# A change to a kernel

A Trainium2 kernel in Tile. Each change is traced through the code before it is run; then its result is given, and at the end why.

## The inputs

From the reference program:

~~~python
D_MODEL = 1024
BATCH = 1
SEQ = 512
DEPTH = 2
DEC_BATCH = 8
DEC_SEQ = 8
PAST_LEN = 4096
PAGE_SIZE = 128
N_AB_LAYERS = (DEPTH + 1) // 2
N_CD_LAYERS = DEPTH // 2
PLE_DIM = 256
D_FF = 4 * D_MODEL
CHUNK = 64
EPS = 1e-6
NEG = -1e30
A_HEADS = 4
A_DH = D_MODEL // (2 * A_HEADS)
A_W = A_HEADS * A_DH
CONV_W = 4
B_HEADS = 4
B_DH = D_MODEL // (2 * B_HEADS)
B_W = B_HEADS * B_DH
ROPE_BASE = 10000.0
C_HEADS = 4
C_DK = 128
C_DV = D_MODEL // (2 * C_HEADS)
C_KW = C_HEADS * C_DK
C_W = C_HEADS * C_DV
D_W = D_MODEL - C_W
D_GROUP = 16
D_GROUPS = D_W // D_GROUP
D_STATE = 64
AB_COLS = 4 * A_W + 2 * A_HEADS + 4 * B_W
CD_COLS = 2 * C_KW + 2 * C_W + D_W
kernel_name = 'hybrid_mlstm_retnet_hgrn2_s5_step'
_first_inputs = setup_inputs
_narrow_inputs = setup_inputs
~~~

The reference program's inputs, by name, type and shape:

~~~text
x_prompt: float32 [1, 512, 1024]
x_sample: float32 [8, 8, 1024]
state_mlstm_conv: float32 [1, 8, 3, 1024]
state_mlstm_C: float32 [1, 8, 4, 128, 128]
state_mlstm_n: float32 [1, 8, 4, 128]
state_mlstm_m: float32 [1, 8, 4]
state_ret: float32 [1, 8, 4, 128, 128]
state_hgrn: float32 [1, 8, 4, 128, 128]
state_s5_re: float32 [1, 8, 32, 64]
state_s5_im: float32 [1, 8, 32, 64]
p_prompt: float32 [2, 1, 512, 256]
p_sample: float32 [2, 8, 8, 256]
norm_mix: float32 [2, 1024]
norm_ff: float32 [2, 1024]
norm_ple: float32 [2, 1024]
norm_final: float32 [1024]
w_in_ab: float32 [1, 1024, 4104]
b_gate_ab: float32 [1, 8]
conv_w_ab: float32 [1, 4, 1024]
conv_b_ab: float32 [1, 1024]
gn_a: float32 [1, 512]
w_out_ab: float32 [1, 1024, 1024]
w_in_cd: float32 [1, 1024, 2560]
lb_logits: float32 [2, 512]
gn_c: float32 [1, 512]
s5_A_re: float32 [1, 32, 64]
s5_A_im: float32 [1, 32, 64]
s5_log_dt: float32 [1, 32]
s5_B_re: float32 [1, 32, 64, 16]
s5_B_im: float32 [1, 32, 64, 16]
s5_C_re: float32 [1, 32, 16, 64]
s5_C_im: float32 [1, 32, 16, 64]
s5_D: float32 [1, 512]
w_glu: float32 [1, 512, 512]
b_glu: float32 [1, 512]
w_out_cd: float32 [1, 1024, 1024]
w_ff1: float32 [2, 1024, 4096]
w_ff2: float32 [2, 4096, 1024]
w_ple_proj: float32 [2, 256, 1024]
w_ple_gate: float32 [2, 1024, 1024]
~~~

## The kernel

This version passes the check below. Parts that the changes do not touch are left out, as marked.

~~~python
import math
from contextlib import ExitStack, contextmanager
import numpy as np
import concourse.bass as bass
import concourse.tile as tile
from concourse import mybir
F32 = mybir.dt.float32
F32R = mybir.dt.float32r
AF = mybir.ActivationFunctionType
ALU = mybir.AluOpType
AX = mybir.AxisListType
PSUM = bass.MemoryType.PSUM
P = 128
NP = 512
NS = 64
NT = NP + NS
HALF = NT // 2
NB = 8
D = 1024
KD = 8
EPS = 1e-6
NEG = -1e30
ISQ = 128.0 ** -0.5
TT = [(0, 128), (128, 128), (256, 128), (384, 128), (512, 64)]
SEB, SGB, EB = 5,3,5
LOP = "fqig"
MAGIC = 12582912.0
def vec_layout():
    cols, n = {}, 0
    for name, w in (("mix0", 8), ("ff0", 8), ("ple0", 8), ("mix1", 8), ("ff1", 8), ("ple1", 8),
                    ("final", 8), ("gna", 4), ("cw", 32), ("cb", 8), ("gnc", 4), ("lb0", 4),
                    ("lb1", 4), ("bglu", 4)):
        cols[name] = (n, n + w)
        n += w
    return cols, n
VC, NV = vec_layout()
def c0_layout():
    cols, n = {}, 0
    for name, w in (("ident", 128), ("qmask", 128), ("vmask", 8), ("m01", NT), ("negp", 128), ("negs", 64),
                    ("sel", 512), ("cos", NT), ("sin", NT), ("rdec", 512), ("rdecs", 256),
                    ("rint", 512), ("rints", 256), ("rkd", 4), ("rkds", 4)):
        cols[name] = (n, n + w)
        n += w
    return cols, n
C0, NC0 = c0_layout()
NCC = C0["negp"][0]
NCA = C0["cos"][0]
def const0():
    c = np.zeros((P, NC0), np.float32)
    def put(name, a):
        lo, hi = C0[name]
        a = np.asarray(a, np.float32)
        c[:a.shape[0], lo:hi] = a.reshape(a.shape[0], -1)
    i = np.arange(P)
    put("ident", np.eye(P))
    put("negp", np.where(i[:, None] <= i[None, :], 0.0, NEG))
    s = np.arange(NS)
    same = (s[:, None] // 8 == s[None, :] // 8) & (s[:, None] <= s[None, :])
    put("negs", np.where(same, 0.0, NEG))
    qm = np.zeros((NB, NS), np.float32)
    qm[s // 8, s] = 1.0
    put("qmask", np.broadcast_to(qm[:4, :32].reshape(1, -1), (P, 128)))
    put("vmask", qm.T)
    sel = np.zeros((36, 4, P), np.float32)
    for h in range(4):
        sel[h, h] = 1.0
        sel[32 + h, h] = 1.0
    put("sel", sel)
    m = np.ones(NT, np.float32)
    m[0:NP:128] = 0.0
    m[NP::8] = 0.0
    put("m01", np.broadcast_to(m, (P, NT)))
    f = np.float32
    inv = (f(10000.0) ** (-np.arange(64, dtype=f) / f(64))).astype(f)
    pos = np.concatenate([np.arange(NP), 4096 + (np.arange(NS) % 8)]).astype(f)
    ang = (pos[None, :] * inv[:, None]).astype(f).astype(np.float64)
    co, si = np.cos(ang), np.sin(ang)
    put("cos", np.concatenate([co, co], 0))
    put("sin", np.concatenate([si, -si], 0))
    lg = np.log1p(-np.exp2(-5.0 - np.arange(4))).astype(np.float64)
    rel = i[None, :] - i[:, None]
    put("rdec", np.stack([np.where(rel >= 0, np.exp(np.maximum(rel, 0) * g), 0.0) * ISQ for g in lg], 1))
    rs = s[None, :] - s[:, None]
    put("rdecs", np.stack([np.where(same, np.exp(np.maximum(rs, 0) * g), 0.0) * ISQ for g in lg], 1))
    put("rint", np.broadcast_to(np.stack([np.exp((i + 1.0) * g) for g in lg])[None], (P, 4, P)))
    put("rints", np.broadcast_to(np.stack([np.exp((s % 8 + 1.0) * g) for g in lg])[None], (P, 4, NS)))
    put("rkd", np.stack([np.exp((127.0 - i) * g) * ISQ for g in lg], 1))
    put("rkds", np.stack([np.exp((7.0 - s % 8) * g) * ISQ for g in lg], 1))
    return c
def level_masks():
    i = np.arange(P)
    lev = []
    for b in (32, 16, 8, 4, 2, 1):
        m = (i[:, None] // (2 * b) == i[None, :] // (2 * b)) & (i[:, None] % (2 * b) < b)
        lev.append(m[:, i % (2 * b) >= b])
    lev.append(np.eye(P))
    return np.concatenate(lev, 1).astype(np.float32)
NLEV = 6 * 64 + P
RDEC = [(float(np.exp(128 * g)), float(np.exp(8 * g))) for g in np.log1p(-np.exp2(-5.0 - np.arange(4)))]
class Weights:
    def __init__(self):
        self.parts = []
    def add(self, *key):
        self.parts.append(key)
        return len(self.parts) - 1
AB = dict(q=0, k=512, v=1024, o=1536, i=2048, f=2052, rq=2056, rk=2568, rv=3080, rg=3592)
CD = dict(q=0, f=512, i=1024, g=1536, u=2048)
# ... lines 108 to 117 left out
        _, name, layer, c0, k0 = key
# ... lines 119 to 121 left out
        _, name, layer, c0, k0 = key
# ... lines 123 to 128 left out
        _, name, layer, c0, k0 = key
# ... lines 130 to 132 left out
class K:
    def __init__(self, ctx, tc, A, units):
        self.ctx, self.tc, self.nc, self.A, self.units = ctx, tc, tc.nc, A, units
        nc = self.nc
        e = ctx.enter_context
        self.cp = e(tc.tile_pool(name="cp", bufs=1))
        self.rp = e(tc.tile_pool(name="rp", bufs=1))
        self.xp = e(tc.tile_pool(name="xp", bufs=8))
        self.wp = e(tc.tile_pool(name="wp", bufs=2))
        self.np_ = e(tc.tile_pool(name="np", bufs=2))
        self.nn = 0
        self.vec = self.cp.tile([P, NV], F32, name="vec")
        nc.scalar.dma_start(self.vec, A["vec"])
        self.one = self.cp.tile([P, 1], F32, name="one")
        nc.vector.memset(self.one, 1.0)
        self.ones = self.cp.tile([P, P], F32R, name="ones")
        nc.vector.memset(self.ones.bitcast(F32), 1.0)
        self.eps = self.cp.tile([P, 1], F32, name="eps")
        nc.vector.memset(self.eps, EPS)
        nc.scalar.preload_act_table_set("natural_log_exp_and_others")
        self.cc = self.cp.tile([P, NCC], F32, name="cc")
        g = lambda n: self.cc[:, C0[n][0]:C0[n][1]]
        self.ident, self.qmask, self.vmask, self.m01 = g("ident"), g("qmask"), g("vmask")[:NS], g("m01")
        self.lb = self.cp.tile([P, 4], F32, name="lb")
        self.lbB = self.cp.tile([P, 4], F32, name="lbB")
        self.gnh = self.cp.tile([P, 4], F32, name="gnh")
        self.bh = self.cp.tile([P, 4], F32, name="bh")
        self.lev = self.cp.tile([P, NLEV], mybir.dt.uint8, name="lev")
        dp = e(tc.tile_pool(name="dp", bufs=1, space=bass.MemoryType.DRAM))
        dram = lambda n, w: [dp.tile([P, w], F32, name=f"{n}{i}") for i in range(4)]
        self.Ed, self.Gd, self.Td = dram("Ed", 1024), dram("Gd", 1152), dram("Td", 1024)
        self.sud, self.yd = dram("sud", NT), dram("yd", NT)
        self.prd = [dp.tile([P, NT], F32, name=f"prd{i}") for i in range(8)]
        self.Rd = dram("Rd", 3 * 512)
        self.PR = self.rp.tile([P, 32], F32, name="s5PR")
        self.PI = self.rp.tile([P, 32], F32, name="s5PI")
        self.h = [self.rp.tile([P, NT], F32, name=f"h{k}") for k in range(KD)]
    @contextmanager
    def psum(self, nb):
        with self.tc.tile_pool(name="pb", bufs=nb, space=PSUM) as self.pb:
            with self.tc.tile_pool(name="pm", bufs=8 - 2 * nb, space=PSUM) as self.pm:
                yield
    def v(self, name, j):
        return self.vec[:, VC[name][0] + j:VC[name][0] + j + 1]
    lo_pool = False
    def fetch(self, *key):
        i = self.units.add(*key)
        raw = self.wp.tile([P, 8 * P], F32, name=f"wr{i}", tag="wr")
        self.nc.sync.dma_start(raw, self.A["w"][i])
        return raw
    def parts(self, raw, pool=None):
        nc = self.nc
        pool = pool or self.wp
        hi = pool.tile([P, 8 * P], F32R, name="wh", tag="wh")
        lo = pool.tile([P, 8 * P], F32R, name="wl", tag="wl")
        nc.scalar.copy(hi, raw)
        (nc.gpsimd if self.lo_pool else nc.vector).tensor_tensor(lo, raw, hi.bitcast(F32), ALU.subtract)
        return hi.rearrange("p (k n) -> p k n", k=8), lo.rearrange("p (k n) -> p k n", k=8)
    def unit(self, *key, pool=None):
        return self.parts(self.fetch(*key), pool)
    def mm3(self, ps, wh, wl, xh, xl, first, last, halves=(0, 1), bank=None):
        mm = self.nc.tensor.matmul
        for a, b in ((wh, xh), (wh, xl), (wl, xh)):
            for j in halves:
                mm(ps[:, j if bank is None else bank, :HALF], a, b[:, j * HALF:(j + 1) * HALF],
                   start=first and a is wh and b is xh, stop=last and a is wl)
    def bulk(self):
        return self.pb.tile([P, 2, 512], F32, name="pb", tag="pb")
    def cols(self, w, xs, klist=range(8)):
        ps = self.bulk()
        ks = list(klist)
        for i, k in enumerate(ks):
            self.mm3(ps, w[0][:, k], w[1][:, k], xs[i][0], xs[i][1], i == 0, i == len(ks) - 1)
        return ps
    @staticmethod
    def pv(ps):
        return ps[:, :, :HALF]
    @staticmethod
    def sv(t):
        return t.rearrange("p (a b) -> p a b", a=2)
    def split(self, src, scale=None, pool=None):
        pool = pool or self.xp
        hi = pool.tile([P, NT], F32R, name="xh", tag="xh")
        lo = pool.tile([P, NT], F32R, name="xl", tag="xl")
        self.split_into(hi, lo, src, scale)
        return hi, lo
    def split_into(self, hi, lo, src, scale=None):
        nc = self.nc
        if scale is None:
            nc.scalar.copy(hi, src)
            nc.vector.tensor_tensor(lo, src, hi.bitcast(F32), ALU.subtract)
        else:
            nc.scalar.mul(hi, src, scale)
            nc.vector.scalar_tensor_tensor(lo, src, scale, hi.bitcast(F32), ALU.mult, ALU.subtract)
    def newton(self, r, m, t):
        nc = self.nc
        nc.vector.tensor_tensor(t, r, r, ALU.mult)
        nc.vector.scalar_tensor_tensor(t, t, -0.5, m, ALU.mult, ALU.mult)
        return nc.vector.scalar_tensor_tensor(r, t, 1.5, r, ALU.add, ALU.mult)
    def newton_sum(self, r, ps, t):
        nc = self.nc
        nc.vector.tensor_tensor(t, r, r, ALU.mult)
        nc.vector.scalar_tensor_tensor(t, t, -0.5 / D, ps, ALU.mult, ALU.mult)
        return nc.vector.scalar_tensor_tensor(r, t, 1.5, r, ALU.add, ALU.mult)
    def rsqrt(self, r, m, t):
        nc = self.nc
        I32 = mybir.dt.int32
        nc.vector.tensor_scalar(t.bitcast(I32), m.bitcast(I32), 1, None, ALU.logical_shift_right)
        nc.vector.tensor_scalar(r.bitcast(I32), t.bitcast(I32), -1.0, float(0x5f3759df), ALU.mult, ALU.add)
        for _ in range(3):
            ins = self.newton(r, m, t)
        return ins
    def norm(self, g, first=None, dve=False, tables=True):
        nc = self.nc
        xs = []
        r = self.np_.tile([P, NT], F32, name="r", tag="r", bufs=1)
        acc = [self.np_.tile([P, NT], F32, name="sqa", tag="sqa") for _ in range(2)]
        for k in range(KD):
# ... lines 251 to 254 left out
            else:
                t = self.np_.tile([P, NT], F32, name="sq", tag="sq")
# ... lines 257 to 259 left out
        def stat():
            if not done:
                done.append(1)
                if tables:
                    with self.tc.high_priority(400):
                        make()
                else:
                    make()
            return r
        def make():
            tt, stt = nc.vector.tensor_tensor, nc.vector.scalar_tensor_tensor
            hi, lo = (self.np_.tile([P, NT], F32R, name=f"sq{i}", tag="sq") for i in "hl")
# ... lines 272 to 288 left out
    def load(self):
        nc = self.nc
        with self.tc.tile_pool(name="lp", bufs=2) as lp:
# ... lines 292 to 301 left out
            for n2 in range(2):
                for n in range(4):
                    ps = self.cols(ws[n2], self.xple, (2 * n, 2 * n + 1))
                    o = lp.tile([P, NT], F32, name="po", tag="po", bufs=3)
# ... lines 306 to 310 left out
    def embed_in(self, l, pool, eng, xp=None):
        self.xple, ts = [], []
        for k in range(2):
            t = pool.tile([P, NT], F32, name="pin", tag="fu")
            eng.dma_start(t, self.A["pT"][l, k])
            ts.append(t)
        self.xple += [self.split(t, pool=xp or pool) for t in ts]
        return ts
    def finish(self, n0, gate, pt):
        nc = self.nc
        tt, stt = nc.vector.tensor_tensor, nc.vector.scalar_tensor_tensor
        ones = pt.tile([P, P], F32, name="ones", tag="ones", bufs=1)
        nc.vector.memset(ones, 1.0)
        acc = self.np_.tile([P, NT], F32, name="sqa", tag="sqa")
        for k in range(n0):
            if k == 0:
                nc.scalar.activation(acc, self.h[k], AF.Square)
            else:
                t = self.np_.tile([P, NT], F32, name="sq", tag="sq")
# ... lines 330 to 332 left out
        for j in range(2):
            s = slice(j * HALF, (j + 1) * HALF)
            pst = self.pmt()[:, :HALF]
            for n in range(n0, KD):
                last = gate(n, j)
                t = self.np_.tile([P, NT], F32, name="sq", tag="sq")[:, :HALF]
# ... lines 339 to 343 left out
            q, r = (pt.tile([P, HALF], F32, name=f"f{i}", tag=f"f{i}") for i in range(2))
# ... lines 345 to 352 left out
    def ff(self, l, hooks={}):
        nc = self.nc
        xs, r = self.norm(f"ff{l}")
        with self.tc.tile_pool(name=f"ff{l}", bufs=12) as up, self.tc.tile_pool(name=f"fa{l}", bufs=3) as ap:
            for b in range(4):
                us = []
                for n in range(8):
# ... lines 360 to 363 left out
                    u = ap.tile([P, NT], F32, name="fu", tag="fu")
                    nc.vector.scalar_tensor_tensor(self.sv(u), self.pv(ps), 0.0, self.sv(r()), ALU.max, ALU.mult)
                    nc.scalar.activation(u, u, AF.Square)
                    hi = up.tile([P, NT], F32R, name="uh", tag="uh")
                    lo = up.tile([P, NT], F32R, name="ul", tag="ul")
# ... lines 369 to 378 left out
    def ple(self, l, xq=None):
        nc = self.nc
        with self.tc.tile_pool(name=f"pl{l}", bufs=1) as pp, self.tc.tile_pool(name=f"pt{l}", bufs=2) as pt:
            prj = []
            if l == 0:
                for n in range(8):
                    o = pp.tile([P, NT], F32, name=f"prj{n}")
                    nc.sync.dma_start(o, self.prd[n])
                    prj.append(o)
            for n2 in range(2 if l else 0):
                w = self.unit("col2", "w_ple_proj", l, n2 * 512, 0)
                for n in range(4):
                    ps = self.cols(w, self.xple, (2 * n, 2 * n + 1))
                    o = pp.tile([P, NT], F32, name=f"prj{n2 * 4 + n}")
# ... lines 393 to 395 left out
            for n in range(8 if l == 0 else 4):
                w = self.unit("col", "w_ple_gate", l, n * P, 0)
                ps = self.cols(w, xs)
                z = pt.tile([P, NT], F32, name="z", tag="z")
# ... lines 400 to 405 left out
            with self.tc.tile_pool(name="wf", bufs=4) as wf:
                ws = [self.unit("col", "w_ple_gate", l, n * P, 0, pool=wf) for n in range(4, 8)]
                banks = {}
                def gate(n, j):
# ... lines 410 to 416 left out
                    z = pt.tile([P, NT], F32, name="z", tag="z")[:, :HALF]
# ... lines 418 to 423 left out
    def out_proj(self, name, k0, xs):
        nc = self.nc
        for n2 in range(4):
            w = self.unit("col4", name, 0, n2 * 256, k0)
            for n in range(2):
                ps = self.cols(w, xs, range(4 * n, 4 * n + 4))
                i = n2 * 2 + n
                nc.vector.tensor_tensor(self.sv(self.h[i]), self.sv(self.h[i]), self.pv(ps), ALU.add)
    def pmt(self):
        return self.pm.tile([P, 512], F32, name="pm", tag="pm")
    def transposes(self, src, n=P):
        nc = self.nc
        a, b = self.pmt(), self.pmt()
        for i, (t0, tn) in enumerate(TT):
            dst = a[:tn, i * n:(i + 1) * n] if i < 4 else b[:tn, :n]
            nc.tensor.transpose(dst, src[:n, t0:t0 + tn], self.ident[:n, :n])
        return a, b
    def gate_products(self, xs, mp):
        ps = self.cols(self.gate_w, xs)
        gv = mp.tile([4, 10], F32, name="gv")
        self.nc.scalar.dma_start(gv, self.A["gv"])
        return ps, gv
    def gate_rows(self, ps, r, gv, mp):
        nc = self.nc
        gi = mp.tile([4, NT], F32, name="gi")
        self.gR = mp.tile([P, NT], F32, name="gR")
        nc.gpsimd.memset(self.gR, 0.0)
        lf = self.gR[0:4]
        pv, rv = self.pv(ps), self.sv(r)
        nc.vector.tensor_tensor(self.sv(lf), pv[32:36], rv[32:36], ALU.mult)
        nc.vector.tensor_tensor(self.sv(gi), pv[0:4], rv[0:4], ALU.mult)
        return gi, lf, gv
    def gates(self, g, mq, mp):
        nc = self.nc
        gi, lf, gv = g
        e = mp.tile([4, NT], F32, name="ge")
# ... lines 460 to 466 left out
        b = mp.tile([4, NT], F32, name="gb")
        nc.vector.tensor_tensor_scan(b, self.m01[:4], lf, 0.0, ALU.mult, ALU.add)
        i2 = mp.tile([4, NT], F32, name="gi2")
# ... lines 470 to 475 left out
        m = mp.tile([4, NT], F32, name="gm")
        nc.vector.tensor_tensor_scan(m, lf, i2, 0.0, ALU.add, ALU.max)
        mo = mp.tile([4, 9], F32, name="gmo")
# ... lines 479 to 481 left out
        mprev = mp.tile([4, 4], F32, name="gmp")
# ... lines 483 to 486 left out
        R = self.gR
        X = mq.tile([36, 2, NT], F32R, name="gX")
# ... lines 489 to 491 left out
        cs = lambda t: t[:, NP:].rearrange("p (c t) -> p c t", c=8)
        tt(cp(R[32:36]), cp(R[0:4]), cp(al)[:, :, 127:128].to_broadcast([4, 4, 128]), ALU.add)
        tt(cs(R[32:36]), cs(R[0:4]), cs(al)[:, :, 7:8].to_broadcast([4, 8, 8]), ALU.add)
        ts(R[64:68], m, -1.0, None, ALU.mult)
        x1 = e
        tt(cp(x1), cp(al), mprev.unsqueeze(2).to_broadcast([4, 4, 128]), ALU.add)
        tt(cs(x1), cs(al), m0.unsqueeze(2).to_broadcast([4, 8, 8]), ALU.add)
        for j, t in enumerate((al, x1)):
            nc.vector.tensor_copy(X[0:4, j], t)
            tt(X[32:36, j], t, X[0:4, j].bitcast(F32), ALU.subtract)
        cols = mq.tile([P, 5, 12], F32, name="gcols")
        ps = self.pmt()
        for i, (t0, tn) in enumerate(TT):
            nc.tensor.transpose(ps[:tn, i * 68:(i + 1) * 68], R[:68, t0:t0 + tn], self.ident[:68, :68])
        pp = ps[:, :340].rearrange("p (i c) -> p i c", i=5)
        for a, n in ((slice(0, 4), P), (slice(4, 5), NS)):
            nc.vector.tensor_copy(cols[:n, a, 0:4], pp[:n, a, 0:4])
            nc.scalar.activation(cols[:n, a, 4:8], pp[:n, a, 32:36], AF.Exp)
# ... lines 510 to 512 left out
    def conv(self, ps, r, j, hp):
        nc = self.nc
        ext = hp.tile([P, NP + 3 + 88], F32, name="ext", tag="ext")
        pe = ext[:, :NP + 3]
        se = ext[:, NP + 3:].rearrange("p (b t) -> p b t", b=NB)
        nc.gpsimd.memset(pe[:, :3], 0.0)
        nc.gpsimd.tensor_copy(se[:, :, :3], self.cst[:, j])
        tt = nc.vector.tensor_tensor
        tt(pe[:, 3:3 + HALF], ps[:, 0, :HALF], r[:, :HALF], ALU.mult)
        tt(pe[:, 3 + HALF:], ps[:, 1, :NP - HALF], r[:, HALF:NP], ALU.mult)
        tt(se[:, :, 3:], ps[:, 1, NP - HALF:HALF].rearrange("p (b t) -> p b t", b=NB),
           r[:, NP:].rearrange("p (b t) -> p b t", b=NB), ALU.mult)
        nc.gpsimd.tensor_copy(self.cop[:, j], pe[:, NP:NP + 3])
        nc.gpsimd.tensor_copy(self.cos_[:, j], se[:, :, 8:11])
        acc = hp.tile([P, NT], F32, name="acc", tag="acc", bufs=4)
        for o, i in ((acc[:, :NP], lambda q: pe[:, q:q + NP]),
                     (acc[:, NP:].rearrange("p (b t) -> p b t", b=NB), lambda q: se[:, :, q:q + 8])):
            nc.vector.tensor_scalar(o, i(0), self.v("cw", 4 * j), self.v("cb", j), ALU.mult, ALU.add)
            for q in range(1, 4):
                nc.vector.scalar_tensor_tensor(o, i(q), self.v("cw", 4 * j + q), o, ALU.mult, ALU.add)
        sg = hp.tile([P, NT], F32, name="sg", tag="sg")
# ... lines 534 to 536 left out
    def c(self, name):
        lo, hi = C0[name]
        if hi <= NCA:
            return self.c0[:, lo - NCC:hi - NCC]
        return self.c0b[:, lo - NCA:hi - NCA]
    def mlstm_in(self, h, xs, r, hp):
# ... lines 543 to 546 left out
        ps = self.cols(self.unit("col", "w_in_ab", 0, AB["v"] + h * P, 0), xs)
        vT = hp.tile([P, NT], F32, name="vT", tag="vT")
        tt(self.sv(vT), self.pv(ps), self.sv(r), ALU.mult)
        ps = self.cols(self.unit("col", "w_in_ab", 0, AB["o"] + h * P, 0), xs)
        oT = hp.tile([P, NT], F32, name="oT", tag="oT", bufs=2)
# ... lines 552 to 554 left out
    def mlstm(self, h, ins, cols, X, hp):
# ... lines 556 to 558 left out
        V = hp.tile([P, 5, 132], F32, name="V", tag="V", bufs=2)
        nc.gpsimd.memset(V[:, :, 128:129], 1.0)
        self.evac_tm(V, self.transposes(vT))
        O = hp.tile([P, 5, P], F32, name="O", tag="O")
        po = self.transposes(oT)
        ts(O[:, 0:4], po[0].rearrange("p (a b) -> p a b", a=4), 1.0, None, ALU.add)
        ts(O[:NS, 4], po[1][:NS, :P], 1.0, None, ALU.add)
        Kt = hp.tile([P, 5, P], F32, name="Kt", tag="Kt", bufs=2)
        pk = self.transposes(kT)
        for i, (t0, tn) in enumerate(TT):
            src = pk[0][:, i * P:(i + 1) * P] if i < 4 else pk[1][:tn, :P]
            nc.scalar.mul(Kt[:tn, i], src, cols[:tn, i, 4 + h:5 + h])
        sel = self.sel[:, h]
        W = hp.tile([P, NT], F32, name="W", tag="W", bufs=2)
        wi = hp.tile([P, NT], F32, name="wi", tag="wi")
        pa, px, pz = self.pmt(), self.pmt(), self.pmt()
        nc.tensor.matmul(pa, sel, X[:, 0, :NP], start=True, stop=True)
        nc.tensor.matmul(px, sel, X[:, 1, :NP], start=True, stop=True)
        nc.tensor.matmul(pz[:, 0:NS], sel, X[:, 0, NP:], start=True, stop=True)
        nc.tensor.matmul(pz[:, NS:2 * NS], sel, X[:, 1, NP:], start=True, stop=True)
        c4 = lambda t: t.rearrange("p (c t) -> p c t", c=4)
        tt(c4(W[:, :NP]), c4(pa), self.c("negp").unsqueeze(1).to_broadcast([P, 4, P]), ALU.add)
        tt(W[:NS, NP:], pz[:NS, :NS], self.c("negs")[:NS], ALU.add)
        nc.scalar.activation(wi[:, :NP], px, AF.Exp)
        nc.scalar.activation(wi[:, NP:], pz[:, NS:2 * NS], AF.Exp)
        for i, (t0, tn) in enumerate(TT):
            nc.scalar.activation(W[:tn, t0:t0 + tn], W[:tn, t0:t0 + tn], AF.Exp, bias=cols[:tn, i, h:h + 1])
        pa, pz = self.pmt(), self.pmt()
        for i, (t0, tn) in enumerate(TT):
            dst = pa[:, t0:t0 + tn] if i < 4 else pz[:tn, :tn]
            nc.tensor.matmul(dst, kT[:, t0:t0 + tn], qT[:, t0:t0 + tn], start=True, stop=True)
        stt(W[:, :NP], pa, 0.25 * ISQ, W[:, :NP], ALU.mult, ALU.mult)
        stt(W[:NS, NP:], pz[:NS, :NS], 0.25 * ISQ, W[:NS, NP:], ALU.mult, ALU.mult)
        qi = hp.tile([P, NT], F32, name="qi", tag="qi", bufs=2)
        stt(qi, qT, 0.5, wi, ALU.mult, ALU.mult)
        Cs = hp.tile([P, 4, 129], F32, name="Cs", tag="Cs")
        for c in range(4):
            if c % 2 == 0:
                pu = self.pmt().rearrange("p (a b) -> p a b", a=2)
            nc.tensor.matmul(pu[:, c % 2, :129], Kt[:, c], V[:, c, :129], start=True, stop=True)
            if c == 0:
                nc.scalar.copy(Cs[:, 0], pu[:, 0, :129])
# ... lines 601 to 605 left out
        hs = hp.tile([P, 5, P], F32, name="hs", tag="hs")
        st = hp.tile([P, 4, 5], F32, name="st", tag="st")
        dd, rd, ss = st[:, 0], st[:, 1], st[:, 2]
        nc.gpsimd.memset(st, 1.0)
        for i, (t0, tn) in enumerate(TT):
            if i % 2 == 0:
                po = self.pmt().rearrange("p (a b) -> p a b", a=2)
            o = po[:tn, i % 2, :129]
            nc.tensor.matmul(o, W[:tn, t0:t0 + tn], V[:tn, i, :129], start=True, stop=i == 0)
            if 0 < i < 4:
                nc.tensor.matmul(o, qi[:, t0:t0 + tn], Cs[:, i - 1], start=False, stop=True)
            if i == 4:
                self.sample_state(o, qd, C0s)
# ... lines 619 to 623 left out
            stt(hs[:tn, i], po[:tn, i % 2, :128], rd[:tn, i:i + 1], O[:tn, i], ALU.mult, ALU.mult)
        self.state_out("Cs", h, 129, C0s, Kt, V, wi[:, NP + 7::8], hp)
        self.head_out(hs, st, hp, self.v("gna", h), None)
    def evac_tm(self, dst, ps):
        nc = self.nc
        nc.scalar.copy(dst[:, 0:4, :P], ps[0].rearrange("p (a b) -> p a b", a=4))
        nc.scalar.copy(dst[:NS, 4, :P], ps[1][:NS, :P])
    def state_in(self, name, h, n):
        t = self.sp.tile([P, NB, n], F32, name="s_in", tag="s_in")
        self.nc.sync.dma_start(t, self.A[name][h])
        return t
    def state_out(self, name, h, n, C, Kt, V, dec, hp):
        nc = self.nc
        Cn = C
        if dec is not None and not isinstance(dec, float):
            nc.gpsimd.tensor_tensor(Cn, C, dec.unsqueeze(2).to_broadcast([P, NB, n]), ALU.mult)
        for b0, b1 in ((0, 3), (3, 6), (6, 8)):
            ps = self.pmt()[:, :(b1 - b0) * n]
            Vm = hp.tile([NS, 3, n], F32, name="Vm", tag="Vm", bufs=2)[:, :b1 - b0]
            nc.gpsimd.tensor_tensor(Vm, V[:NS, 4, :n].unsqueeze(1).to_broadcast([NS, b1 - b0, n]),
                                    self.vmask[:, b0:b1].unsqueeze(2).to_broadcast([NS, b1 - b0, n]), ALU.mult)
            nc.tensor.matmul(ps, Kt[:NS, 4], Vm.rearrange("p b n -> p (b n)"), start=True, stop=True)
            o = Cn[:, b0:b1].rearrange("p b n -> p (b n)")
            if isinstance(dec, float):
                nc.vector.scalar_tensor_tensor(o, C[:, b0:b1].rearrange("p b n -> p (b n)"), dec, ps, ALU.mult, ALU.add)
            else:
                nc.vector.tensor_tensor(o, o, ps, ALU.add)
        nc.sync.dma_start(self.A[name][h], Cn)
    def qdiag(self, q, hp, tag="qd"):
        qd = hp.tile([P, 2, 4, 32], F32, name="qd", tag=tag, bufs=1)
        self.nc.gpsimd.tensor_tensor(qd, q[:, NP:].rearrange("p (g t) -> p g t", g=2).unsqueeze(2).to_broadcast([P, 2, 4, 32]),
                                     self.qmask.rearrange("p (b t) -> p b t", b=4).unsqueeze(1).to_broadcast([P, 2, 4, 32]),
                                     ALU.mult)
        return qd
    def sample_state(self, o, qd, S0):
        for b in range(4):
            for g in range(2):
                self.nc.tensor.matmul(o[32 * g:32 * g + 32], qd[:, g, b], S0[:, 4 * g + b], start=False, stop=b == 3)
    def head_out(self, hs, st, hp, scale, gate):
# ... lines 663 to 665 left out
        for i, (t0, tn) in enumerate(TT):
            sq = hp.tile([P, P], F32, name="hsq", tag="hsq")
            nc.scalar.activation(sq[:tn], hs[:tn, i], AF.Square, accum_out=ss[:tn, i:i + 1])
        nc.vector.tensor_scalar(m, ss, 1.0 / 128, EPS, ALU.mult, ALU.add)
        self.rsqrt(rr, m, t)
        for n, a in ((P, slice(0, 4)), (NS, slice(4, 5))):
            nc.vector.tensor_tensor(hs[:n, a], hs[:n, a], rr[:n, a].unsqueeze(2).to_broadcast([n, a.stop - a.start, P]), ALU.mult)
        pa, pz = self.pmt(), self.pmt()
        for i, (t0, tn) in enumerate(TT):
            dst = pa[:, t0:t0 + tn] if i < 4 else pz[:, :tn]
            nc.tensor.transpose(dst, hs[:tn, i], self.ident[:tn, :tn])
        o = self.mo.tile([P, NT], F32, name="mo", tag="mo")
        for s, src in ((slice(0, NP), pa), (slice(NP, NT), pz[:, :NS])):
            if gate is None:
                nc.vector.tensor_scalar(o[:, s], src, scale, None, ALU.mult)
            else:
                nc.vector.scalar_tensor_tensor(o[:, s], src, scale, gate[:, s], ALU.mult, ALU.mult)
        self.mixed.append(o)
    def rope(self, ps, hp, tag):
        nc = self.nc
        o = hp.tile([P, NT], F32, name=tag, tag="acc", bufs=4)
        t = hp.tile([P, NT], F32, name="rt", tag="O")
        pv = self.pv(ps)
        nc.vector.tensor_tensor(self.sv(o), pv, self.sv(self.cosr), ALU.mult)
        for a, b in ((0, 64), (64, 0)):
            nc.vector.tensor_tensor(self.sv(t)[a:a + 64], pv[b:b + 64], self.sv(self.sinr)[b:b + 64], ALU.mult)
        nc.gpsimd.tensor_tensor(o, o, t, ALU.add)
        return o
    def retention(self, h, xs, r, hp):
# ... lines 695 to 698 left out
        ps = self.cols(self.unit("col", "w_in_ab", 0, AB["rv"] + h * P, 0), xs)
        vT = hp.tile([P, NT], F32, name="vT", tag="vT")
        tt(self.sv(vT), self.pv(ps), self.sv(r), ALU.mult)
        ps = self.cols(self.unit("col", "w_in_ab", 0, AB["rg"] + h * P, 0), xs)
        gT = hp.tile([P, NT], F32, name="oT", tag="oT", bufs=2)
        sg = hp.tile([P, NT], F32, name="sg", tag="sg")
# ... lines 705 to 707 left out
        V = hp.tile([P, 5, 132], F32, name="V", tag="V", bufs=2)
        self.evac_tm(V, self.transposes(vT))
        Kt = hp.tile([P, 5, P], F32, name="Kt", tag="Kt", bufs=2)
        pk = self.transposes(kT)
        nc.scalar.mul(Kt[:, 0:4], pk[0].rearrange("p (c d) -> p c d", c=4), self.c("rkd")[:, h:h + 1])
        nc.scalar.mul(Kt[:NS, 4], pk[1][:NS, :P], self.c("rkds")[:NS, h:h + 1])
        W = hp.tile([P, NT], F32, name="W", tag="W", bufs=2)
        pa, pz = self.pmt(), self.pmt()
        for i, (t0, tn) in enumerate(TT):
            dst = pa[:, t0:t0 + tn] if i < 4 else pz[:tn, :tn]
            nc.tensor.matmul(dst, kT[:, t0:t0 + tn], qT[:, t0:t0 + tn], start=True, stop=True)
        c4 = lambda t: t.rearrange("p (c t) -> p c t", c=4)
        tt(c4(W[:, :NP]), c4(pa), self.c("rdec")[:, h * P:(h + 1) * P].unsqueeze(1).to_broadcast([P, 4, P]), ALU.mult)
        tt(W[:NS, NP:], pz[:NS, :NS], self.c("rdecs")[:NS, h * NS:(h + 1) * NS], ALU.mult)
        qi = hp.tile([P, NT], F32, name="qi", tag="qi", bufs=2)
        nc.gpsimd.tensor_tensor(c4(qi[:, :NP]), c4(qT[:, :NP]),
                                self.c("rint")[:, h * P:(h + 1) * P].unsqueeze(1).to_broadcast([P, 4, P]), ALU.mult)
        nc.gpsimd.tensor_tensor(qi[:, NP:], qT[:, NP:], self.c("rints")[:, h * NS:(h + 1) * NS], ALU.mult)
        S = hp.tile([P, 4, P], F32, name="Cs", tag="Cs")
        pu = self.pmt().rearrange("p (a b) -> p a b", a=4)
        for c in range(4):
            nc.tensor.matmul(pu[:, c], Kt[:, c], V[:, c, :P], start=True, stop=True)
        nc.scalar.copy(S[:, 0], pu[:, 0])
        for c in range(1, 4):
# ... lines 732 to 735 left out
        hs = hp.tile([P, 5, P], F32, name="hs", tag="hs")
        st = hp.tile([P, 4, 5], F32, name="st", tag="st")
        nc.gpsimd.memset(st, 1.0)
        self.attend(W, V, qi, S, qd, S0, hs)
        self.state_out("rs", h, P, S0, Kt, V, RDEC[h][1], hp)
        self.head_out(hs, st, hp, 0.5, gT)
    def attend(self, W, V, qi, S, qd, S0, hs):
        nc = self.nc
        po, pz = self.pmt(), self.pmt()
        for i, (t0, tn) in enumerate(TT):
            o = po[:, t0:t0 + tn] if i < 4 else pz[:tn, :P]
            nc.tensor.matmul(o, W[:tn, t0:t0 + tn], V[:tn, i, :P], start=True, stop=i == 0)
            if 0 < i < 4:
                nc.tensor.matmul(o, qi[:, t0:t0 + tn], S[:, i - 1], start=False, stop=True)
            if i == 4:
                self.sample_state(o, qd, S0)
        nc.scalar.copy(hs[:, 0:4], po.rearrange("p (a b) -> p a b", a=4))
        nc.scalar.copy(hs[:NS, 4], pz[:NS, :P])
    def mix0(self):
        nc, tc = self.nc, self.tc
        with ExitStack() as st:
            mp = st.enter_context(tc.tile_pool(name="m0", bufs=1))
            self.mo = st.enter_context(tc.tile_pool(name="mo0", bufs=8))
            self.c0 = mp.tile([P, NCA - NCC], F32, name="c0")
            self.sel = mp.tile([36, 4, P], F32R, name="sel")
            self.cst = mp.tile([P, 8, NB, 3], F32, name="cst")
            self.cop = mp.tile([P, 8, 3], F32, name="cop")
            self.cos_ = mp.tile([P, 8, NB, 3], F32, name="cos_")
            self.mixed = []
            xs, r = self.norm("mix0", dve=True, tables=False)
            inner = st.enter_context(ExitStack())
            hp = inner.enter_context(tc.tile_pool(name="h0", bufs=1))
            self.sp = inner.enter_context(tc.tile_pool(name="s0", bufs=2))
            with tc.tile_pool(name="g0", bufs=1) as gp:
# ... lines 770 to 777 left out
            for h in range(4):
# ... lines 779 to 781 left out
                if h == 1:
                    self.c0b = inner.enter_context(tc.tile_pool(name="cb", bufs=1)).tile([P, NC0 - NCA], F32, name="c0b")
# ... lines 784 to 793 left out
            xo = st.enter_context(tc.tile_pool(name="xo0", bufs=4))
            self.out_proj("w_out_ab", 4, [self.split(o, pool=xo) for o in self.mixed[4:]])
    def tiny(self, name, n=32):
        return self.tp.tile([P, n], F32, name=name)
    def pexp(self, o, x):
# ... lines 799 to 810 left out
        i = self.tp.tile([P, 32], mybir.dt.int32, name="pe_i")
        nc.vector.tensor_copy(i, n)
        stt(o, t, 1.0, i.bitcast(F32), ALU.add, ALU.mult)
    def cmul(self, orr, oi, ar, ai, br, bi, t):
        tt = self.nc.vector.tensor_tensor
        tt(orr, ar, br, ALU.mult)
        tt(t, ai, bi, ALU.mult)
        tt(orr, orr, t, ALU.subtract)
        tt(oi, ar, bi, ALU.mult)
        tt(t, ai, br, ALU.mult)
        tt(oi, oi, t, ALU.add)
    def s5_tables(self, sp):
# ... lines 823 to 825 left out
        s5a = sp.tile([P, 96], F32, name="s5a")
# ... lines 827 to 840 left out
        pr, pi = sp.tile([P, 9, 32], F32, name="s5pr"), sp.tile([P, 9, 32], F32, name="s5pi")
# ... lines 842 to 866 left out
        tb = sp.tile([P, 8, 32], F32, name="s5tb")
        def powers(r_, i_, base):
            for m in (1, 2, 4):
                lo, hi = base + m, base + 2 * m
                br = r_[:, base + m - 1:base + m].to_broadcast([P, m, 32])
                bi = i_[:, base + m - 1:base + m].to_broadcast([P, m, 32])
                self.cmul(r_[:, lo:hi], i_[:, lo:hi], r_[:, base:lo], i_[:, base:lo], br, bi, tb[:, :m])
                yield
        yield from powers(pr, pi, 1)
        PR, PI = self.PR, self.PI
# ... lines 877 to 879 left out
        W1, W2 = sp.tile([P, 9, 32], F32, name="s5w1"), sp.tile([P, 9, 32], F32, name="s5w2")
# ... lines 881 to 885 left out
        Y1, Y2 = sp.tile([P, 8, 32], F32, name="s5y1"), sp.tile([P, 8, 32], F32, name="s5y2")
        yr, yi = sp.tile([P, 8, 32], F32, name="s5yr"), sp.tile([P, 8, 32], F32, name="s5yi")
# ... lines 888 to 897 left out
    def unit_length(self, c, s, q, t):
        nc = self.nc
        tt = nc.vector.tensor_tensor
        tt(q, c, c, ALU.mult)
        tt(t, s, s, ALU.mult)
        tt(q, q, t, ALU.add)
        nc.vector.tensor_scalar(q, q, -0.5, 1.5, ALU.mult, ALU.add)
        tt(c, c, q, ALU.mult)
        tt(s, s, q, ALU.mult)
    def s5_phases(self, sp, mag, co, si):
        nc = self.nc
        tt = nc.vector.tensor_tensor
        self.m8 = sp.tile([P, 32], F32, name="s5m8")
# ... lines 911 to 922 left out
    def s5_turn(self, sp, ct):
# ... lines 924 to 926 left out
        R = sp.tile([P, 2, 8, 64], F32, name="s5R", tag="s5t")
        M = sp.tile([P, 8, 64], F32, name="s5M", tag="s5E")
        C, S = R[:, 0], R[:, 1]
# ... lines 930 to 944 left out
    def s5_hooks(self, st):
        nc = self.nc
        sp = st.enter_context(self.tc.tile_pool(name="s5k", bufs=1))
        W = {}
        def tables():
            self.sD = sp.tile([16, 32], F32, name="s5D")
            nc.sync.dma_start(self.sD, self.A["s5D"])
            lev = sp.tile([P, NLEV], F32, name="levf", tag="s5t")
            nc.sync.dma_start(lev, self.A["lev"])
            nc.gpsimd.tensor_copy(self.lev, lev)
            self.zer = sp.tile([16, 4, 112], F32, name="s5zero")
            nc.gpsimd.memset(self.zer, 0.0)
            self.bounds(sp)
            yield
            W["t"] = yield from self.s5_tables(sp)
        pieces = tables()
        def piece(n=2):
            for _ in range(n):
                next(pieces, None)
        def elem(ct):
            W1, W2, Y1, Y2 = W["t"]
            gs = slice(8 * ct, 8 * ct + 8)
            G = sp.tile([P, 8, 9, 16], F32, name="s5G", tag="s5G")
            ET = sp.tile([P, 8, 8, 16], F32, name="s5ET", tag="s5ET")
            t = sp.tile([P, 8, 9, 16], F32, name="s5t", tag="s5t")
            tt = nc.vector.tensor_tensor
            for o, m, T1, T2, q in ((ET, 8, Y1, Y2, 0), (G, 9, W1, W2, 1)):
                bc = sp.tile([P, 2, 8, 16], F32, name="s5bc", tag="s5bc")
# ... lines 973 to 980 left out
        def prod(ct, q):
            G, ET = W[ct]
            gs = slice(8 * ct + 4 * q, 8 * ct + 4 * q + 4)
            E = sp.tile([P, 4, P], F32, name="s5E", tag="s5E")
            KT = sp.tile([16, 4, P], F32, name="s5KT", tag="s5KT")
# ... lines 986 to 997 left out
            dg = sp.tile([16, 4, 16], F32, name="s5dg", tag="s5dg")
# ... lines 999 to 1021 left out
    def s5_in(self, xs, rf, sp):
        nc = self.nc
        self.ya = []
        self.Z = sp.tile([P, 32, 73], F32, name="s5Z")
        self.U = sp.tile([P, 32, 72], F32, name="s5U")
        self.smp = sp.tile([P, 32, 8], F32, name="s5smp")
        nc.sync.dma_start(self.Z[:, :, 0:8], self.A["s5x"].rearrange("p (g b) -> p g b", b=8))
        nc.gpsimd.memset(self.Z[:, :, 8:9], 0.0)
        for ct in range(4):
# ... lines 1031 to 1034 left out
            su = sp.tile([P, 8, 72], F32, name="su", tag="su", bufs=2)
# ... lines 1036 to 1044 left out
    def s5_state(self, sp):
# ... lines 1046 to 1048 left out
        for ct in range(4):
            R = [sp.tile([P, 512], F32, name="sR", tag="sE", bufs=SEB) for _ in range(3)]
            for j, a in enumerate(R):
                nc.sync.dma_start(a, self.Rd[ct][:, 512 * j:512 * j + 512])
            C, S, M = R
            for q in range(2):
                E = sp.tile([P, 4, P], F32, name="sE", tag="sE", bufs=SEB)
# ... lines 1056 to 1064 left out
            w, t = (sp.tile([P, 512], F32, name=f"s5w{i}", tag="su", bufs=2) for i in range(2))
# ... lines 1066 to 1074 left out
        tmp = sp.tile([P, 2, 256], F32, name="s5tmp", tag="su", bufs=2)
# ... lines 1076 to 1085 left out
        fin = sp.tile([P, 32], F32, name="s5fin")
        nc.gpsimd.tensor_copy(fin, Z[:, :, 72])
        nc.sync.dma_start(self.A["s5p"], fin)
    def s5_out(self, sp, cts):
        nc = self.nc
        Z, U = self.Z, self.U
        for ct in cts:
            yd = self.yd[ct].rearrange("(g h) (i c) -> h i g c", h=16, i=8)
            Y = sp.tile([P, 8, 72], F32, name="sY", tag="su", bufs=2)
            for q in range(2):
                G = sp.tile([P, 4, 9, 16], F32, name="sG", tag="sG", bufs=SGB)
                T = sp.tile([P, 4, P], F32, name="sT", tag="sE", bufs=SEB)
# ... lines 1098 to 1110 left out
            t = sp.tile([P, NT], F32, name="gt", tag="su", bufs=2)
# ... lines 1112 to 1117 left out
    def s5_glu(self, sp, hp):
# ... lines 1119 to 1121 left out
        for n2 in range(2):
            w = self.unit("glu", n2 * 256)
            for n in range(2):
                i = 2 * n2 + n
                ps = self.cols(w, xs, range(4 * n, 4 * n + 4))
                t = sp.tile([P, NT], F32, name="gt", tag="su", bufs=2)
                nc.scalar.activation(self.sv(t), self.pv(ps), AF.Tanh, bias=self.bh[:, i:i + 1], scale=0.5)
                s = sp.tile([P, NT], F32, name="gs", tag="su", bufs=2)
# ... lines 1130 to 1134 left out
    def hgrn(self, h, xs, r, hp):
        nc = self.nc
        tt, ts, stt = nc.vector.tensor_tensor, nc.vector.tensor_scalar, nc.vector.scalar_tensor_tensor
        tile_ = lambda name, bufs=1: hp.tile([P, NT], F32, name=name, tag=name, bufs=bufs)
        def col(s):
            self.lo_pool = s in LOP
            w = self.unit("col", "w_in_cd", 0, CD[s] + h * P, 0)
            self.lo_pool = False
            return self.cols(w, xs)
        ps = col("f")
        z, k = tile_("z"), tile_("k")
        uw = hp.tile([P, 2, NT], F32, name="uw", tag="uw")
# ... lines 1147 to 1163 left out
        ps = col("q")
        q = tile_("q", 2)
        stt(self.sv(q), self.pv(ps), ISQ, self.sv(r), ALU.mult, ALU.mult)
        ps = col("i")
        vT = tile_("z")
        tt(self.sv(vT), self.pv(ps), self.sv(r), ALU.mult)
        ps = col("g")
# ... lines 1171 to 1174 left out
        V = hp.tile([P, 5, P], F32, name="V", tag="V", bufs=2)
# ... lines 1176 to 1178 left out
        dec = hp.tile([P, 12], F32, name="dec", tag="dec")
# ... lines 1180 to 1189 left out
        Kt = hp.tile([P, 5, P], F32, name="Kt", tag="Kt")
        self.evac_tm(Kt, self.transposes(kl))
        W = hp.tile([P, 640], F32, name="W", tag="W")[:, :NT]
# ... lines 1193 to 1229 left out
        S = hp.tile([P, 4, P], F32, name="Cs", tag="Cs")
# ... lines 1231 to 1239 left out
        hs = hp.tile([P, 5, P], F32, name="hs", tag="W")
        st = hp.tile([P, 4, 5], F32, name="st", tag="st")
# ... lines 1242 to 1245 left out
    def bounds(self, mp):
# ... lines 1247 to 1250 left out
        d = mp.tile([P, 32], F32, name="lbd")
        e = mp.tile([P, 32], F32, name="lbe")
        t = mp.tile([P, 4], F32, name="lbt")
# ... lines 1254 to 1266 left out
    def mix1(self):
        nc, tc = self.nc, self.tc
        with ExitStack() as st:
            mp = st.enter_context(tc.tile_pool(name="m1", bufs=1))
            self.mo = st.enter_context(tc.tile_pool(name="mo1", bufs=4))
# ... lines 1272 to 1274 left out
            sp = inner.enter_context(tc.tile_pool(name="s5", bufs=1))
            hp = inner.enter_context(tc.tile_pool(name="h1", bufs=1))
            self.sp = inner.enter_context(tc.tile_pool(name="s1", bufs=1))
# ... lines 1278 to 1290 left out
            xo = st.enter_context(tc.tile_pool(name="xo1", bufs=4))
            self.out_proj("w_out_cd", 0, [self.split(o, pool=xo) for o in self.mixed])
def build(tc, A, units):
    with ExitStack() as ctx:
# ... lines 1295 to 1299 left out
        with k.psum(3):
            with tc.tile_pool(name="xq", bufs=4) as xq:
# ... lines 1302 to 1308 left out
def feat(a):
    a = np.asarray(a)
    return np.ascontiguousarray(a.reshape(a.shape[0], -1, P).transpose(1, 2, 0))
def host_arrays(w):
    w = {n: np.asarray(a) for n, a in w.items()}
    vec = np.zeros((P, NV), np.float32)
    def put(name, a):
        lo, hi = VC[name]
        vec[:, lo:hi] = a
# ... lines 1318 to 1339 left out
    C = np.concatenate([w["state_mlstm_C"][0], w["state_mlstm_n"][0][..., None]], -1)
# ... lines 1341 to 1344 left out
    two = lambda a: np.concatenate([a, a], 0)
# ... lines 1346 to 1355 left out
OUTS = {"yT": (8, P, NT), "m": (4, 9), "cop": (P, 8, 3), "cos": (P, 8, NB, 3), "Cp": (4, P, 129), "Cs": (4, P, NB, 129),
        "hgp": (4, P, P), "hgs": (4, P, NB, P), "s5p": (P, 32), "s5s": (P, 256), "rp": (4, P, P), "rs": (4, P, NB, P)}
NU = 219
def kernel(**inputs):
# ... lines 1360 to 1364 left out
    A = {}
    for n, a in arrays.items():
        A[n[3:-5]] = nc.dram_tensor(n, a.shape, mybir.dt.from_np(a.dtype), kind="ExternalInput").ap()
    A["w"] = nc.dram_tensor("in_w_dram", (NU, P, 8 * P), F32, kind="ExternalInput").ap()
    for n, shape in OUTS.items():
        A[n] = nc.dram_tensor(f"out_{n}_dram", shape, F32, kind="ExternalOutput").ap()
# ... lines 1371 to 1388 left out
    return tuple(np.ascontiguousarray(a) for a in out)
~~~

## The check

Each version is built for the chip and then run in the instruction-level simulator with its race detector on. The run must end, and the outputs must be finite and agree with the reference within bounds. A version can fail by a data race, a semaphore race, a deadlock, NaN or inf, wrong values, a read of memory that it has not written, or a refusal by the build. The simulator fills memory that was never written with NaN and refuses most reads of bytes that still belong to an earlier tile. Tile gives a tile its slot at its first write; tiles of one tag take their slots in the order in which the code first writes them, while other ready work may be reordered; a deadlock over slots is found when the kernel is built.

## Change 1, to the kernel above

~~~diff
--- before.py
+++ after.py
@@ -36,7 +36,7 @@
 VC, NV = vec_layout()
 def c0_layout():
     cols, n = {}, 0
-    for name, w in (("ident", 128), ("qmask", 128), ("vmask", 8), ("m01", NT), ("negp", 128), ("negs", 64),
+    for name, w in (("ident", 128), ("qmask", 128), ("vmask", 12), ("m01", NT), ("negp", 128), ("negs", 64),
                     ("sel", 512), ("cos", NT), ("sin", NT), ("rdec", 512), ("rdecs", 256),
                     ("rint", 512), ("rints", 256), ("rkd", 4), ("rkds", 4)):
         cols[name] = (n, n + w)
@@ -60,7 +60,7 @@
     qm = np.zeros((NB, NS), np.float32)
     qm[s // 8, s] = 1.0
     put("qmask", np.broadcast_to(qm[:4, :32].reshape(1, -1), (P, 128)))
-    put("vmask", qm.T)
+    put("vmask", np.concatenate([qm.T, qm[:4].T + qm[4:].T], 1))
     sel = np.zeros((36, 4, P), np.float32)
     for h in range(4):
         sel[h, h] = 1.0
@@ -634,21 +634,28 @@
         return t
     def state_out(self, name, h, n, C, Kt, V, dec, hp):
         nc = self.nc
-        Cn = C
-        if dec is not None and not isinstance(dec, float):
-            nc.gpsimd.tensor_tensor(Cn, C, dec.unsqueeze(2).to_broadcast([P, NB, n]), ALU.mult)
-        for b0, b1 in ((0, 3), (3, 6), (6, 8)):
-            ps = self.pmt()[:, :(b1 - b0) * n]
-            Vm = hp.tile([NS, 3, n], F32, name="Vm", tag="Vm", bufs=2)[:, :b1 - b0]
-            nc.gpsimd.tensor_tensor(Vm, V[:NS, 4, :n].unsqueeze(1).to_broadcast([NS, b1 - b0, n]),
-                                    self.vmask[:, b0:b1].unsqueeze(2).to_broadcast([NS, b1 - b0, n]), ALU.mult)
-            nc.tensor.matmul(ps, Kt[:NS, 4], Vm.rearrange("p b n -> p (b n)"), start=True, stop=True)
-            o = Cn[:, b0:b1].rearrange("p b n -> p (b n)")
+        if not isinstance(dec, float):
+            nc.gpsimd.tensor_tensor(C, C, dec.unsqueeze(2).to_broadcast([P, NB, n]), ALU.mult)
+        def add(o, ps):
             if isinstance(dec, float):
-                nc.vector.scalar_tensor_tensor(o, C[:, b0:b1].rearrange("p b n -> p (b n)"), dec, ps, ALU.mult, ALU.add)
+                nc.vector.scalar_tensor_tensor(o, o, dec, ps, ALU.mult, ALU.add)
             else:
                 nc.vector.tensor_tensor(o, o, ps, ALU.add)
-        nc.sync.dma_start(self.A[name][h], Cn)
+        Vm = hp.tile([NS, 4, P], F32, name="Vm", tag="Vm", bufs=2)
+        nc.gpsimd.tensor_tensor(Vm, V[:NS, 4, :P].unsqueeze(1).to_broadcast([NS, 4, P]),
+                                self.vmask[:, 8:].unsqueeze(2).to_broadcast([NS, 4, P]), ALU.mult)
+        ps = [self.pmt() for _ in range(2)]
+        rows = [slice(32 * g, 32 * g + 32) for g in range(2)]
+        for g in range(2):
+            nc.tensor.matmul(ps[g], Kt[rows[g], 4], Vm[rows[g]].rearrange("p b n -> p (b n)"), start=True, stop=True)
+        if n > P:
+            pn = self.pmt()[:, :8]
+            nc.tensor.matmul(pn, Kt[:NS, 4], self.vmask[:, :8], start=True, stop=True)
+        for g in range(2):
+            add(C[:, 4 * g:4 * g + 4, :P], ps[g].rearrange("p (b n) -> p b n", b=4))
+        if n > P:
+            add(C[:, :, P], pn)
+        nc.sync.dma_start(self.A[name][h], C)
     def qdiag(self, q, hp, tag="qd"):
         qd = hp.tile([P, 2, 4, 32], F32, name="qd", tag=tag, bufs=1)
         self.nc.gpsimd.tensor_tensor(qd, q[:, NP:].rearrange("p (g t) -> p g t", g=2).unsqueeze(2).to_broadcast([P, 2, 4, 32]),
~~~

### Trace

1. The diff, hunk by hunk.
- `c0_layout`: `vmask` grows from 8 to 12 columns; all later offsets in `C0`, and `NCC`, `NCA`, `NC0`, move by 4; tile `cc` grows.
- `const0`: four columns `qm[:4].T + qm[4:].T` are appended to `vmask`.
- `state_out`, head: alias `Cn` and the test `dec is not None` go; the three-trip loop goes; helper `add` is new.
- `state_out`, body: one `Vm` tile `[NS, 4, P]` (tag "Vm", pool `hp`); two "pm" tiles `ps[0]`, `ps[1]` with one 32-row matmul each; for `n > P` a third "pm" tile `pn`; adds into `C`; the same store.

2. Do the shifted offsets stay consistent? New offsets: `vmask` 256..268, `m01` 268..844, `NCC` = 844 (was 840), `negp` 844..972, `negs` to 1036, `sel` to 1548, `NCA` = 1548. `cc` is `[P, NCC]` and is sliced through `C0[n]`. `c0` has width `NCA - NCC` = 704, unchanged, and `c0b` has `NC0 - NCA`, unchanged. `c(name)` subtracts `NCC` or `NCA` from `C0[name]`, so the relative columns are those of before. The instructions that fill `cc`, `c0`, `c0b` and `sel` are in left-out lines (`load`, `mix0`); no claim is made on them.

3. The constant itself. `qm.T` is `[64, 8]`, `qm[:4].T + qm[4:].T` is `[64, 4]`, the concatenation `[64, 12]`, and `put` writes `c[:64, 256:268]`, 12 columns. Column 8+j of token s is 1 when `s // 8` is j or j+4. Token 0: batch 0, column 8. Token 31: batch 3, column 11. Token 32: batch 4, column 8. Token 63: batch 7, column 11. Inside rows 0..31 column 8+j selects batch j only; inside rows 32..63 it selects batch 4+j only. The only printed readers of `self.vmask` are in `state_out`, and both slice it: `[:, 8:]` and `[:, :8]`.

4. Does the new product equal the old one? `Vm[s, j, :] = V[s, 4, :128] * vmask[s, 8+j]`, all 64 rows and 512 columns written by the one GpSimd instruction, whose operands are all SBUF. `V[:NS, 4, :P]` is written by `evac_tm`: `nc.scalar.copy(dst[:NS, 4, :P], ps[1][:NS, :P])`. For g = 0 the matmul contracts rows 0..31 of `Kt[:, 4]` (`[32, 128]`) with `Vm` (`[32, 512]`): block j is the sum of k·v over the tokens of batch j, added into `C[:, 0:4, :P]`. For g = 1 rows 32..63 give batch 4+j, added into `C[:, 4:8, :P]`. The old loop contracted all 64 rows against an 8-column mask; the extra rows contributed zeros. The sums agree.

5. Column 128, `n = 129` (mLSTM). The old code multiplied `V[:, 4, 128]`, set by `nc.gpsimd.memset(V[:, :, 128:129], 1.0)`, with the mask, which yields the mask. The new `pn = Kt[:NS, 4].T @ vmask[:, :8]` is `[128, 8]` with the same sums. Both operands are F32 and start at partition 0 with 64 rows. `C[:, :, P]` is `[128, 8]` with an element step of 129 inside the partition, a whole number of fp32 elements, last element at 7·129 + 128 = 1031, the last of 8·129 = 1032. The writes `[:, 0:4, :128]`, `[:, 4:8, :128]` and `[:, :, 128]` cover the whole of `C` once each.

6. Decay. With a tensor `dec`, `C` is scaled in place first, as `Cn = C` did, then `o + ps`. With a float, `o * dec + ps` reads the same bytes that `C[:, b0:b1]` named before; `retention` passes `n = P`, so the two adds decay all 8 batches once. Can `dec` be `None`, now unguarded? `mlstm` passes `wi[:, NP + 7::8]`, `retention` passes `RDEC[h][1]`, a `float(...)`. The call in `hgrn` is left out; its printed line `dec = hp.tile([P, 12], F32, name="dec", tag="dec")` shows a decay tile, but the argument is not printed.

7. Row tiles and banks. The g = 0 matmul reads partitions 0..31, the g = 1 matmul partitions 32..63, so they are different row tiles that can overlap. The Trainium skill, "PSUM — Partial Sum Buffer", warns that two TensorE writes from different row tiles into one bank collide. `ps = [self.pmt() for _ in range(2)]` gives two tiles of `[P, 512]` F32, 2 KiB per partition, one full bank each; both are live until their adds, so the banks differ. The Trainium skill, "TensorE: Matmul & The Clock Gate", states that the row position comes from where both operands start, at 0/32/64/96; `Kt[rows[1], 4]` and `Vm[rows[1]]` both start at 32, and the output starts at partition 0 with 128 partitions. N = 512 fills one bank exactly, with `start=True, stop=True`.

8. Does the third tile `pn` exhaust the pool? `pm` has `8 - 2 * nb` slots; the printed `k.psum(3)` gives 2. The value of `nb` around `mix0` is left out, so the small case is run: `mlstm` with `pa, px, pz` is written in the same pattern and says nothing about the count. With 2 slots: `ps[0]` takes slot A, `ps[1]` slot B. `pn` waits for a release. The release of `ps[0]` needs `add(C[:, 0:4, :P], ps[0]...)`, which depends on the g = 0 matmul and the GpSimd scaling of `C`, neither on `pn`. So the add runs, A is freed, the `pn` matmul is written, its add follows. Earlier "pm" tiles (`po` in `mlstm`) are released by the `stt(hs...)` lines, which precede `state_out`. No cycle forms.

9. `pn` reusing a bank. If `pn` lands in slot A, it follows the VectorE read of `ps[0]`, which itself waited for the completion of the g = 0 matmul; so the 64-row matmul never shares a bank in time with the 32-row one. It cannot take slot B before the add of `ps[1]` for the same reason. Its `start=True` clears the bits and overwrites the 8 columns that are read.

10. VectorE operands and neighbours. Each add has one SBUF tensor input (`o`) and one PSUM input, within the limit of one PSUM tensor input. Shapes are `[128, 4, 128]` on both sides. The removed loop held no explicit waits; the order scale, adds, store on `C` comes from Tile's tracking, as does the earlier read of `C` by `sample_state`.

11. SBUF. `Vm` goes from 3·129·4 = 1548 B to 4·128·4 = 2048 B per partition, two buffers: about 1000 B more in `h0` and up to 1024 B more in `h1` (from 1536 B). `cc` goes from 3360 B to 3376 B. The total cannot be formed from the printed lines; the growth is small.

12. Weighing. No certain fault appears in the printed lines. The riskiest new access is the pair of row-tiled matmuls, closed by `ps = [self.pmt() for _ in range(2)]`. The remaining risks are about 1 KiB more SBUF in a crowded layout and the unprinted `hgrn` argument and constant loads. The version should pass.

Verdict before the run: it passes the check (chance of passing: 82 in 100).

### Result

The version passed the check. It also gave the right result on a Trainium2 chip.

## Why change 1 passed

A near version failed with a data race:

~~~text
PsumBankConflict: PSUM bank conflict (core 0): PE WRITE(pm_919) and the earlier PE WRITE(pm_919) both use PSUM bank 6, partitions 0-31, and nothing orders them: the earlier instruction is PE instruction #462 and engine PE is only synchronized with PE instructions through #449. PSUM collision: two Tensor Engine matmuls from different row tiles (stationary operands at SBUF partitions 0 and 32, tiling mode 32x128) write the same PSUM bank quadrant (partitions 0-127 and 0-127) without ordering. The PE array runs different row tiles of one tiling mode concurrently; on trn2 this is NRT error 1004 (PSUM_COLLISION) at 4 or more fp32 columns per matmul and silently wrong sums at 1-2 columns.
[cut]
~~~

From that version to this one:

~~~diff
--- before.py
+++ after.py
@@ -37,5 +37,5 @@
 def c0_layout():
     cols, n = {}, 0
-    for name, w in (("ident", 128), ("qmask", 128), ("vmask", 4), ("m01", NT), ("negp", 128), ("negs", 64),
+    for name, w in (("ident", 128), ("qmask", 128), ("vmask", 12), ("m01", NT), ("negp", 128), ("negs", 64),
                     ("sel", 512), ("cos", NT), ("sin", NT), ("rdec", 512), ("rdecs", 256),
                     ("rint", 512), ("rints", 256), ("rkd", 4), ("rkds", 4)):
@@ -61,5 +61,5 @@
     qm[s // 8, s] = 1.0
     put("qmask", np.broadcast_to(qm[:4, :32].reshape(1, -1), (P, 128)))
-    put("vmask", qm[:4].T + qm[4:].T)
+    put("vmask", np.concatenate([qm.T, qm[:4].T + qm[4:].T], 1))
     sel = np.zeros((36, 4, P), np.float32)
     for h in range(4):
@@ -644,5 +644,5 @@
         Vm = hp.tile([NS, 4, P], F32, name="Vm", tag="Vm", bufs=2)
         nc.gpsimd.tensor_tensor(Vm, V[:NS, 4, :P].unsqueeze(1).to_broadcast([NS, 4, P]),
-                                self.vmask.unsqueeze(2).to_broadcast([NS, 4, P]), ALU.mult)
+                                self.vmask[:, 8:].unsqueeze(2).to_broadcast([NS, 4, P]), ALU.mult)
         ps = [self.pmt() for _ in range(2)]
         rows = [slice(32 * g, 32 * g + 32) for g in range(2)]
@@ -651,6 +651,5 @@
         if n > P:
             pn = self.pmt()[:, :8]
-            for g in range(2):
-                nc.tensor.matmul(pn[:, 4 * g:4 * g + 4], Kt[rows[g], 4], self.vmask[rows[g]], start=True, stop=True)
+            nc.tensor.matmul(pn, Kt[:NS, 4], self.vmask[:, :8], start=True, stop=True)
         for g in range(2):
             add(C[:, 4 * g:4 * g + 4, :P], ps[g].rearrange("p (b n) -> p b n", b=4))
~~~

The exposed place is TensorE writes from two row tiles. The rule comes from the Trainium skill, "PSUM — Partial Sum Buffer": matmuls from different row tiles of one tiling mode must not write one bank × quadrant unordered. The message states the same rule, so the two agree.

The near version computed column 128 with `nc.tensor.matmul(pn[:, 4 * g:4 * g + 4], Kt[rows[g], 4], self.vmask[rows[g]], start=True, stop=True)` for g = 0 and 1. The stationary operands start at partitions 0 and 32, and both outputs lie in the one tile `pn`, in columns 0..3 and 4..7 of one bank. The message names this shape: both writes go to `pm_919` in bank 6, with "stationary operands at SBUF partitions 0 and 32". The pair is these two matmuls: `ps[0]` and `ps[1]` are separate tiles, and the version that replaces only this pair, with the mask it needs, passes. Each writes 4 fp32 columns, the width at which both sources give error 1004; no run of that version on a chip is shown.

This version fills `pn` with one 64-row matmul, `nc.tensor.matmul(pn, Kt[:NS, 4], self.vmask[:, :8], start=True, stop=True)`, which needs the 8-column per-batch mask and explains the 12 = 8 + 4 columns of `vmask`. The remaining 32-row pair is kept in different banks by `ps = [self.pmt() for _ in range(2)]`.

The trace in hindsight. Step 7 decided it: the two 32-row matmuls write separate one-bank tiles. Steps 5 and 9 covered the single `pn` matmul, the line that differs from the near version. One detail of step 10 is false: it gives the shape `[128, 4, 128]` for each add, but the add of `pn` into `C[:, :, P]` is `[128, 8]`, as step 5 has it; the verdict does not rest on it. Steps 2, 6, 8 and 11 rested on left-out lines: the constant loads, the `dec` argument in `hgrn`, the value of `nb` around `mix0`, and the SBUF total. The pass settles these: the shifted offsets load correctly, `hgrn` passes a usable `dec`, the third "pm" tile causes no slot deadlock, and the larger `Vm` fits.

To carry over. When a change splits a contraction into matmuls whose operands start at different 32-partition offsets, check that no two of them from different row tiles of one tiling mode write one bank × quadrant unordered (a PSUM tile of its own for each is one way), small side products included. Disjoint columns of one bank do not separate them.
